# A change to a kernel

A Trainium2 kernel in raw Bass. Each change is traced through the code before it is run; then its result is given, and at the end why.

## The inputs

From the reference program:

~~~python
D_MODEL = 1024
BATCH = 1
SEQ = 256
DEPTH = 1
ML_HEADS = 4
ML_HEAD_DIM = 256
ML_W = ML_HEADS * ML_HEAD_DIM
ML_CHUNK = 64
SC_W = D_MODEL
CONV_K = 3
SB_HEADS = 16
SB_HEAD_DIM = 64
SB_W = SB_HEADS * SB_HEAD_DIM
SB_BLOCK = 128
N_BRANCH = 3
D_FF = 4 * D_MODEL
EPS = 1e-6
SPLIT_SIZES = (ML_W, ML_W, ML_W, ML_W, ML_HEADS, ML_HEADS,
               SC_W, SC_W, SC_W,
               SB_W, SB_W, SB_W,
               D_MODEL, D_MODEL, D_MODEL)
N_IN = sum(SPLIT_SIZES)
LRU_WIDTH = D_MODEL // 4
LRU_BLOCKS = 4
LRU_BLOCK_W = LRU_WIDTH // LRU_BLOCKS
LRU_CONV = 4
LRU_C = 8.0
GLA_HEADS = 4
GLA_DV = (D_MODEL // 4) // GLA_HEADS
GLA_DK = GLA_DV // 2
GLA_GATE_RANK = 16
GLA_TAU = 16.0
GLA_CHUNK = 64
MOBA_HEADS = 8
MOBA_DH = (D_MODEL // 2) // MOBA_HEADS
MOBA_BLOCK = 256
MOBA_TOPK = 3
MOBA_Q_CHUNK = 128
REL_BUCKETS = 32
REL_MAX_DIST = 128
D_FF_2 = -(-8 * D_MODEL // (3 * 256)) * 256
GLA_QK_W = GLA_HEADS * GLA_DK
GLA_V_W = GLA_HEADS * GLA_DV
RMS_EPS = 1e-6
def setup_inputs(seed=0):
    out = dict(first_inputs(seed))
    for name, value in second_inputs(seed + 1).items():
        if name != "x":
            out[name + "_2"] = value
    return out
def setup_inputs(seed=0):
    import zlib
    import numpy as np
    out = dict(_drawn_inputs(seed))
    spreads = {}
    factors = {'ml_norm_g': 4.042,
     'post_mix_norm_2': 3.472,
     'pre_ffn_norm_2': 3.398,
     'post_ffn_norm_2': 17.692,
     'lru_conv_b_2': 2.773,
     'lru_ba_2': 64.0,
     'lru_bx_2': 58.444,
     'gla_gate_b_2': 8.0,
     'gla_norm_2': 5.184,
     'rel_bias_2': 2.998}
    for name, (base, spread) in spreads.items():
        noise = np.random.default_rng([zlib.crc32(name.encode()), seed]).standard_normal(out[name].shape)
        drawn = base * np.exp(spread * noise) if base else spread * noise
        out[name] = __import__('jax').numpy.asarray(drawn.astype(out[name].dtype))
    for name, factor in factors.items():
        out[name] = (out[name] * factor).astype(out[name].dtype)
    return out
~~~

## The kernel

This version passes the check below. Parts that the changes do not touch are left out, as marked.

~~~python
from contextlib import ExitStack
import concourse.bass as bass
import concourse.mybir as mybir
F32 = mybir.dt.float32
F32R = mybir.dt.float32r
ALU = mybir.AluOpType
ACT = mybir.ActivationFunctionType
AX = mybir.AxisListType
P = 128
T = 256
TT = T // P
D = 1024
KD = D // P
NG = 512
UK = 4
# ... lines 16 to 45 left out
STORES = ((0, NG), (NG, 3 * NG // 2), (3 * NG // 2, D))
LANDS, PARTS = 3, 3
# ... lines 48 to 121 left out
_rest = {"0": plain_units("down0"), "1": plain_units("down1")}
# ... lines 123 to 129 left out
FIRST_U, LAST_U = {}, {}
for _u, (_n, _k, _m) in enumerate(UNITS):
    FIRST_U.setdefault(GROUPS[_n][0], _u)
    LAST_U[GROUPS[_n][0]] = _u
NU = len(UNITS)
TILES_APART = {LAST_U["mix0"]: (), LAST_U["mix1"]: (LAST_U["mix0"], LAST_U["mix1"]),
               LAST_U["dn1"] - 1: (), LAST_U["dn1"]: (LAST_U["dn1"] - 1, LAST_U["dn1"])}
ORDER = [("mix0", 0), ("mix1", 0), ("mix0", 1), ("mix1", 1), ("dn0", 0), ("dn0", 1), ("dn1", 0), ("dn1", 1)]
# ... lines 138 to 147 left out
def whole(name):
    return name in BY_TURNS or name[:2] == "up" or name[:2] == "gu" and name != "gu0"
# ... lines 150 to 159 left out
SB0 = LAST_U["sbv1"] + 1
# ... lines 161 to 164 left out
B2 = FIRST_U["lru"]
def build(nc, dram, out):
# ... lines 167 to 193 left out
    land = sb("land", [P, LANDS, UK, NG], side="right")
# ... lines 195 to 326 left out
    tab_out, copies_out, bias_in, stored = (sem(n) for n in ("tab_out", "copies_out", "bias_in", "stored"))
# ... lines 328 to 380 left out
    SUM_AT = {LAST_U[name]: i for i, name in enumerate(SUMMED)}
    block = ctx.enter_context(nc.Block())
    @block.sync
    def _(sp):
        for t in range(TT):
            sp.dma_start(x_tok[:, t, :], dram["x"][t * P:(t + 1) * P, :]).then_inc(x_in[t], 16)
            if t == 0:
                sp.dma_start(lead[:, :], dram["lead"]).then_inc(lead_in, 16)
        def load(u):
            n, k, m = UNITS[u]
            _, weight, segs, *_ = GROUPS[n]
            if u >= LANDS:
                sp.wait_ge(lo_ready, u - LANDS + 1)
            at = 0
            if u == 0:
                (col, w), = segs
                for half, sem_of in enumerate((half_in, landed[0])):
                    ks = slice(half * UK // 2, (half + 1) * UK // 2)
                    sp.dma_start(land[:, 0, ks, :], weights[weight][ks.start * P:ks.stop * P, col:col + w].rearrange(
                        "(k p) n -> p k n", p=P)).then_inc(sem_of, 16)
                return
            if u in PAIR_AT:
                stage, i = pair_of(u)
                k, s, src = (4 if stage == "down" else 2) * i, u % LANDS, weights[weight]
                for i, (c0, c1) in enumerate(((NG, D), (0, NG))):
                    sp.dma_start(land[:, s, i, :], src[k * P:(k + 1) * P, c0:c1]).then_inc(landed[s], 16)
                sp.dma_start(land[:, s, 2:4, :].rearrange("p a n -> p (a n)"),
                             src[(k + 1) * P:(k + 2) * P, :]).then_inc(landed[s], 16)
                return
            if GROUPS[n][0][:2] in ("do", "dn"):
                (col, w), = segs
                for i, tile, count in runs(u):
                    sp.dma_start(land[:, u % LANDS, i:i + count, :],
                                 weights[weight][tile * P:(tile + count) * P, col:col + w].rearrange(
                                     "(k p) n -> p k n", p=P)).then_inc(landed[u % LANDS], 16)
                return
            for i, (col, w) in enumerate(segs):
                src = weights[weight if isinstance(weight, str) else weight[i]]
                sp.dma_start(land[:, u % LANDS, 0:m, at:at + w],
                             src[k * P:(k + m) * P, col:col + w].rearrange("(k p) n -> p k n", p=P)
                             ).then_inc(landed[u % LANDS], 16)
                at += w
        for u in range(NU):
            load(u)
            if u == 2:
                sp.dma_start(con[:, :], dram["con"]).then_inc(ones_in, 16)
                sp.dma_start(w_if[:], dram["w_in"][:, C_IF:C_IF + 2 * ML_H].rearrange(
                    "(k p) n -> p k n", p=P)).then_inc(small_in, 16)
                sp.dma_start(hot[:], dram["hot"]).then_inc(small_in, 16)
                sp.dma_start(sel[:], dram["sel"]).then_inc(small_in, 16)
                sp.dma_start(rel33[0:BUCKETS, :], dram["rel_bias_2"]).then_inc(small_in, 16)
            if u == 5:
                sp.wait_ge(tab_ready, 1)
                sp.dma_start(by_distance.rearrange("a (h j) -> (a h) j", h=MB_H), tab[:]).then_inc(tab_out, 16)
            if u == SB0:
                sp.wait_ge(tab_out, 16)
                sp.dma_start(by_query, by_distance.to_broadcast([P, MB_H * 2 * T])).then_inc(copies_out, 16)
            if u == FIRST_U["up1"]:
                sp.wait_ge(turn_lo, TURN_AT["merged"] + 4)
                sp.wait_ge(turn_hi, TURN_AT["merged"] + 4)
                sp.dma_start(gain_a[:], dram["norm_final_g"].to_broadcast([P, D])).then_inc(gain_in, 16)
            if u == B2 + 4:
                sp.wait_ge(factor_ready, 1)
                sp.dma_start(gw2[:], dram["gla_gate_w2_2"]).then_inc(late_in, 16)
                for i, name in enumerate(("lru_wa_2", "lru_wx_2")):
                    for c in range(LC):
                        sp.dma_start(wab[:, i, c, :], dram[name][2 * c:2 * c + 2].rearrange("b i j -> (b i) j")
                                     ).then_inc(late_in, 16)
            if u == B2 + 5:
                sp.dma_start(gain_b[:], dram["post_mix_norm_2"].to_broadcast([P, D])).then_inc(gain_in, 16)
            if u == B2 + 9:
                sp.wait_ge(copies_out, 16)
                row = MB_H * 2 * T - 1
                sp.dma_start(bias[:, :, 0:P], bass.AP(by_query.tensor, T - 1, [[row, P], [2 * T, MB_H], [1, P]])
                             ).then_inc(bias_in, 16)
                sp.dma_start(bias[:, :, P:3 * P],
                             bass.AP(by_query.tensor, T - 1 - P, [[row, P], [2 * T, MB_H], [1, T]])
                             ).then_inc(bias_in, 16)
            if u == FIRST_U["dn0"]:
                sp.wait_ge(gained, 4)
                sp.dma_start(gain_b[:], dram["post_ffn_norm_2"].to_broadcast([P, D])).then_inc(gain_in, 16)
        for t in range(TT):
            for i, (c0, c1) in enumerate(STORES):
                sp.wait_ge(x_part, TT * len(PIECES) + len(STORES) * t + i + 1)
                sp.dma_start(out[t * P:(t + 1) * P, c0:c1], x_tok[:, t, c0:c1]).then_inc(stored, 16)
        sp.wait_ge(stored, 16 * TT * len(STORES))
    LATE = 16 * (1 + 2 * LC)
    @block.tensor
    def _(pe):
        mm = nc.tensor.matmul
        def lhs_of(act):
            return {"xT": (xT_hi, xT_lo), "ysbT": (ysbT_hi, ysbT_lo), "ymlT": (ymlT_hi, ymlT_lo),
                    "yscT": (yscT_hi, yscT_lo), "aT": (aT_hi, aT_lo), "y2T": (y2T_hi, y2T_lo),
                    "a2T": (a2T_hi, a2T_lo), "mT": (ysbT_hi, ysbT_lo)}[act]
        def turned_ready(stage, tiles):
            pairs = (tiles + 1) // 2
            pe.wait_ge(turn_lo, TURN_AT[stage] + (min(2 * pairs, pairs + 2) if stage == "h4" else pairs))
        def wait_operand(name, act, k1):
            if act == "xT":
                turned_ready("h2" if name[:2] == "up" else
                             "h4" if name[:2] == "gu" else
                             "h3" if B2 <= FIRST_U[name] < FIRST_U["mix0"] else "x", k1)
            elif act == "mT":
                turned_ready("merged", k1)
            elif act == "ysbT":
                pe.wait_ge(sb_y, k1)
            elif act == "ymlT":
                turned_ready("yml", k1)
            elif act == "yscT":
                pe.wait_ge(ysc_lo, (k1 + 3) // 4)
            elif act == "aT":
                pe.wait_ge(a_lo, (k1 + 3) // 4)
            elif act == "a2T":
                pe.wait_ge(act2_lo, k1 // 2)
            elif k1 <= 2 * LC:
                pe.wait_ge(l_lo, 1)
                turned_ready("gla", 2)
            else:
                pe.wait_ge(mb_y, k1 - 4)
        def group_read(n):
            name = GROUPS[n][0]
            for eng, seen in (("act", read_act), ("dve", read_dve)):
                if eng in readers(name):
                    pe.wait_ge(seen, reads_before(n, eng))
            if name[:3] == "mix":
                pe.wait_ge(gained, 3 + int(name[3]))
        def product(u, between):
            n, k0, m = UNITS[u]
            name, _, _, kk, act, form = GROUPS[n]
            xh, xl = lhs_of(act)
            w, s = width(n), u % PARTS
            if k0 == 0 and n >= 2:
                group_read(n - 2)
            for k in range(m):
                if k == 0:
                    pe.wait_ge(lo_ready, u + 1)
                first, end = k0 + k == 0, k0 + k == kk - 1
                if k > 0:
                    between(u, k)
                if k % 2 == 0:
                    wait_operand(name, act, k0 + k + 2)
                if form == "tok":
                    for t in range(TT):
                        to = acc[:, SIDE[n], t, 0:w]
                        ts = slice(t * P, (t + 1) * P)
                        mm(to, xh[:, k0 + k, ts], whi[:, s, k, 0:w], start=first, stop=False)
                        mm(to, xh[:, k0 + k, ts], wlo[:, s, k, 0:w], start=False, stop=False)
                        last = mm(to, xl[:, k0 + k, ts], whi[:, s, k, 0:w], start=False, stop=end)
                else:
                    for c in range(w // P):
                        to = acc[:, SIDE[n], c // 2, (c % 2) * T:(c % 2 + 1) * T]
                        cs = slice(c * P, (c + 1) * P)
                        mm(to, whi[:, s, k, cs], xh[:, k0 + k, :], start=first and c % 2 == 0, stop=False,
                           skip_group_check=True)
                        mm(to, whi[:, s, k, cs], xl[:, k0 + k, :], start=False, stop=False,
                           skip_group_check=True)
                        last = mm(to, wlo[:, s, k, cs], xh[:, k0 + k, :], start=False, stop=end,
                                  skip_group_check=True)
            last.then_inc(units_done, 1)
        def whole_product(u, between):
            n, k0, m = UNITS[u]
# ... lines 542 to 579 left out
        def down_product(u, between):
# ... lines 581 to 586 left out
            if u == LAST_U["dn0"]:
# ... lines 588 to 703 left out
        def first_gated(u, between):
# ... lines 705 to 725 left out
            for k in range(m):
                if k == 0 and first_unit:
                    pe.wait_ge(half_lo, 2)
                elif k == (m // 2 if first_unit else 0):
# ... lines 730 to 828 left out
        def mb_turn(p):
# ... lines 830 to 832 left out
            elif p <= 2:
# ... lines 834 to 887 left out
        def gla_values():
            pe.wait_ge(g_state, 1)
            pe.wait_ge(g_atm, 1)
            for t in range(TT):
                to = M[3][:, t * GD:(t + 1) * GD]
                for i in range(2):
                    n = 2 * t + i
                    o = GLA_CHUNK * i
                    mm(to[o:o + GLA_CHUNK, :], qd[:, n * GLA_CHUNK:(n + 1) * GLA_CHUNK], gstate[:, n, :],
                       start=True, stop=False, skip_group_check=True)
                for h in range(GLA_H):
                    hs = slice(h * GLA_DV, (h + 1) * GLA_DV)
                    last = mm(to[:, hs], gattn[:, h, t, :], gv[:, t, hs], start=False, stop=True,
                              skip_group_check=True)
            last.then_inc(g_o, 1)
        def lru_gates():
            pe.wait_ge(l_conv, 1)
            pe.wait_ge(late_in, LATE)
            pe.wait_ge(row_ready, 2)
            for i in range(2):
                for c in range(LC):
                    for b in range(2):
                        bs = slice(64 * b, 64 * b + 64)
                        last = mm(M[2 * i + b][bs, c * T:(c + 1) * T], wab[bs, i, c, :], lw[bs, 0, c, :],
                                  start=True, stop=True)
            last.then_inc(l_gates, 1)
        def warm(times):
            for _ in range(times):
                mm(acc[:, 1, 1, :], ymlT_hi[:, 0, 0:P], ymlT_hi[:, 0:2, :].rearrange("p a b -> p (a b)"), start=True,
                   stop=True)
        def first_turn():
            for t in range(TT):
                pe.wait_ge(x_in[t], 16)
                for k in range(KD):
                    last = nc.tensor.transpose(M[k // 2][:, (k % 2 * TT + t) * P:(k % 2 * TT + t + 1) * P],
                                               x_tok[:, t, k * P:(k + 1) * P], ident)
                    if t == TT - 1 and k % 2 == 1:
                        last.then_inc(turned, 1)
                if t == 0:
                    warm(4)
        pe.wait_ge(heat_set, 1)
        warm(7)
        pe.wait_ge(lead_in, 16)
        first_turn()
        def between(u, k):
            if k == 1 and u - SB0 in range(2, SB_H + 1, 2):
                sb_turn(u - SB0 - 2)
                sb_turn(u - SB0 - 1)
            if (u, k) == (LAST_U["pml1"], 2):
                pe.wait_ge(read_dve, reads_before(G_AT["pml0"], "dve"))
                turn("merged", tok, half=0)
            if (u, k) == (FIRST_U["out0"], 2):
                pe.wait_ge(read_dve, reads_before(G_AT["pml1"], "dve"))
                turn("merged", tok, half=1)
            if (u, k) == (LAST_U["out1"], 2):
                pe.wait_ge(read_dve, reads_before(G_AT["out0"], "dve"))
                turn("h2", x_tok, half=0)
            if (u, k) == (FIRST_U["up0"], 2):
                pe.wait_ge(read_dve, reads_before(G_AT["out1"], "dve"))
                turn("h2", x_tok, half=1)
            if (u, k) == (LAST_U["down1"], 2):
                pe.wait_ge(xg_ready, 1)
                turn("h3", tok, half=0)
            if (u, k) == (B2, 2):
                pe.wait_ge(xg_ready, 2)
                turn("h3", tok, half=1)
            if (u, k) == (2, 2):
                pe.wait_ge(ones_in, 16)
                spread(0, "x")
            if (u, k) == (B2 + 1, 3):
                spread(1, "h3")
            if (u, k) == (FIRST_U["gu0"], 2):
                pe.wait_ge(x_part, TT * len(PIECES))
                turn("h4", x_tok, half=1)
            if (u, k) == (FIRST_U["gu0"] + 1, 2):
                spread(2, "h4")
            if (u, k) == (B2 + 4, 4):
                gla_rank()
            if (u, k) == (B2 + 5, 2):
                gla_gate()
            if (u, k) == (B2 + 9, 2):
                gla_scores()
            if (u, k) == (B2 + 10, 2):
                gla_additions()
            if (u, k) == (B2 + 11, 2):
                gla_values()
            if (u, k) == (B2 + 12, 4):
                pe.wait_ge(g_y, 1)
                turn("gla", tok, 0, 3)
            if (u, k) == (B2 + 11, 4):
                mb_scores(0)
            if (u, k) == (B2 + 12, 2):
                mb_scores(1)
            if (u, k) == (B2 + 13, 2):
                mb_turn(0)
            if (u, k) == (B2 + 13, 4):
                mb_values(0)
            if (u, k) == (B2 + 14, 1):
                mb_turn(1)
            if (u, k) == (B2 + 14, 2):
                mb_scores(2)
            if (u, k) == (B2 + 14, 3):
                mb_values(1)
            if (u, k) == (B2 + 14, 4):
                mb_scores(3)
            if (u, k) == (B2 + 15, 2):
                mb_turn(2)
            if (u, k) == (B2 + 15, 4):
                mb_values(2)
            if (u, k) == (B2 + 16, 1):
                mb_turn(3)
            if (u, k) == (B2 + 17, 1):
                mb_values(3)
        for u in range(NU):
            name = GROUPS[UNITS[u][0]][0]
            first_k = UNITS[u][1] == 0
            if name == "gu0" and first_k:
                turn_tiles()
            if u in TILES_APART:
                last = tile_product(u, 0)
                if u != LAST_U["dn1"] - 1:
                    last.then_inc(tile_done, 1)
                for v in TILES_APART[u]:
                    tile_product(v, 1).then_inc(units_done, 1)
            elif u in PAIR_AT:
                pair_product(u)
            elif name[:4] == "down" or name[:2] == "dn":
                down_product(u, between)
            elif whole(name):
                whole_product(u, between)
            elif name == "gu0":
                first_gated(u, between)
            elif u < 2:
                first_product(u)
            else:
                product(u, between)
            if u == 1:
                pe.wait_ge(small_in, 64)
                pe.wait_ge(pool_set, 1)
                pe.wait_ge(turn_lo, KD // 2)
                mm(M[1][0:MB_H, :], rel33[:, :], hot[:, :], start=True, stop=True).then_inc(tab_done, 1)
            if u == U_IF:
                if_gates()
            if u == U_IF + 6:
                if_cols()
            i = u - SB0
            if i % 2 == 0 and 2 <= i <= SB_H:
                sb_values(i - 2)
            if i % 2 == 0 and 0 <= i < SB_H:
                sb_scores(i)
# ... lines 1038 to 1051 left out
    def _(act):
# ... lines 1053 to 1059 left out
        def split(u):
            if u >= NU:
                return
            n, k, m = UNITS[u]
            w = width(n)
            act.wait_ge(landed[u % LANDS], land_count(u))
            if u >= PARTS:
                act.wait_ge(units_done, u - PARTS + 1)
            if u in PAIR_AT:
                activate(whi[:, u % PARTS, 1:4, :], land[:, u % LANDS, 1:4, :], ACT.Copy).then_inc(hi_ready, 1)
                return
            activate(whi[:, u % PARTS, 0:m, 0:w], land[:, u % LANDS, 0:m, 0:w], ACT.Copy).then_inc(hi_ready, 1)
# ... lines 1072 to 1105 left out
        def product_done(name):
            act.wait_ge(units_done, LAST_U[name] + 1)
        def tile_square(name, t):
            if t == 0 and name != "dn0":
                act.wait_ge(tile_done, {"mix0": 1, "mix1": 2, "dn1": 3}[name])
# ... lines 1111 to 1260 left out
        activate(whi[:, 0, UK // 2:, :], land[:, 0, UK // 2:, :], ACT.Copy).then_inc(hi_ready, 1)
        turn_split("x", xT_hi, only=(3,))
        act.wait_ge(landed[1], land_count(1))
        activate(whi[:, 1, 0:UK // 2, :], land[:, 1, 0:UK // 2, :], ACT.Copy).then_inc(second_hi, 1)
        activate(whi[:, 1, UK // 2:, :], land[:, 1, UK // 2:, :], ACT.Copy).then_inc(hi_ready, 1)
        for u in range(NU):
            n = UNITS[u][0]
            name = GROUPS[n][0]
            ends = u == LAST_U[name]
            if u == FIRST_U["out0"]:
                turn_split("merged", ysbT_hi, half=1)
            if u == FIRST_U["up0"]:
# ... lines 1273 to 1278 left out
            if u == FIRST_U["gu0"]:
                tile_splits()
                split(u + 1)
# ... lines 1282 to 1299 left out
            if u == LAST_U["down1"]:
                turn_split("h3", xT_hi, half=0)
            if u != LAST_U["mix1"]:
                split(u + 2)
# ... lines 1304 to 1306 left out
            if u > 0 and u - 1 == LAST_U[before] and before[:2] == "up":
                up_leading(before)
            if u > 0 and u - 1 == LAST_U[before] and before[:2] == "gu":
# ... lines 1310 to 1327 left out
            if u == LAST_U["pml1"]:
                turn_split("merged", ysbT_hi, half=0)
            if u == LAST_U["out1"]:
# ... lines 1331 to 1333 left out
            if u == LAST_U["down1"]:
# ... lines 1335 to 1352 left out
            if u - 1 in (LAST_U["mlo0"], LAST_U["mlo1"]):
                j = int(u - 1 > LAST_U["mlo0"])
# ... lines 1355 to 1390 left out
            if u == FIRST_U["psb0"]:
# ... lines 1392 to 1438 left out
            if ends and name == "mix1":
                tile_square("mix1", 0)
                tile_root("mix1", 0)
                tile_square("mix0", 1)
                tile_square("mix1", 1)
                tile_root("mix1", 1)
            if u in (FIRST_U["mix0"] + 1, FIRST_U["dn0"] + 3):
# ... lines 1446 to 1464 left out
    def _(dve):
# ... lines 1466 to 1471 left out
        def split(u):
            if u >= NU:
                return
            n, k, m = UNITS[u]
            w = width(n)
            if u in PAIR_AT:
                pair_split(u)
                return
            dve.wait_ge(hi_ready, u + 1)
            dve.wait_ge(landed[u % LANDS], land_count(u))
            v.tensor_tensor(wlo[:, u % PARTS, 0:m, 0:w], land[:, u % LANDS, 0:m, 0:w],
                            whi[:, u % PARTS, 0:m, 0:w].bitcast(F32), ALU.subtract).then_inc(lo_ready, 1)
        def pair_split(u):
# ... lines 1485 to 1488 left out
            link(v.tensor_tensor(wsum[:, 0:2, :], land[:, s, 0, :].unsqueeze(1).to_broadcast([P, 2, NG]),
                                 land[:, s, 1:4:2, :], ALU.subtract))
            link(v.tensor_tensor(wsum[:, 2, :], land[:, s, 3, :], wsum[:, 0, :], ALU.subtract))
            v.tensor_tensor(wsum[:, 3, :], land[:, s, 2, :], wsum[:, 2, :], ALU.subtract).then_inc(wsum_made, 1)
# ... lines 1493 to 1495 left out
            v.tensor_tensor(wlo[:, u % PARTS, 1:4, :], land[:, s, 1:4, :], whi[:, u % PARTS, 1:4, :].bitcast(F32),
# ... lines 1497 to 1547 left out
        def half_split(u, half):
# ... lines 1549 to 1551 left out
            v.tensor_tensor(wlo[:, u % PARTS, ks, :], land[:, u % LANDS, ks, :], whi[:, u % PARTS, ks, :].bitcast(F32),
# ... lines 1553 to 1583 left out
        def product_done(name):
            dve.wait_ge(units_done, LAST_U[name] + 1)
# ... lines 1586 to 1804 left out
            j = 4 if name[:3] == "mix" else 6
            dve.wait_ge(bank_squared, ORDER.index((name, t)) + 1)
            v.tensor_scalar(mean_sq[:, j, t:t + 1], squares[:, j, 0, t:t + 1], EPS, None,
                            ALU.add).then_inc(mean_ready, 1)
        def tile_inverse(j, t):
            i = t if j == 4 else TT + t
            dve.wait_ge(root_ready, i + 1)
            link(v.reciprocal(rstd[:, j, t:t + 1], root[:, i:i + 1]))
        def residual(j, t, pieces):
            dve.wait_ge(gained, ORDER.index(("mix1" if j == 4 else "dn1", t)) + 1)
            for c0, c1 in pieces:
                v.scalar_tensor_tensor(out=x_tok[:, t, c0:c1], in0=mixed[:, t, c0:c1], scalar=rstd[:, j, t:t + 1],
                                       in1=x_tok[:, t, c0:c1], op0=ALU.mult, op1=ALU.add).then_inc(x_part, 1)
        link(v.memset(one_row[:, :], 1.0))
        dve.wait_ge(lead_in, 16)
        dve.wait_ge(half_in, 16)
        v.tensor_copy(whi[:, 0, 0:UK // 2, :], land[:, 0, 0:UK // 2, :]).then_inc(half_hi, 1)
        turn_split("x", xT_hi, xT_lo, only=(0,))
        dve.wait_ge(half_hi, 1)
        v.tensor_tensor(wlo[:, 0, 0:UK // 2, :], land[:, 0, 0:UK // 2, :], whi[:, 0, 0:UK // 2, :].bitcast(F32),
                        ALU.subtract).then_inc(half_lo, 1)
        turn_split("x", xT_hi, xT_lo, only=(1,))
        dve.wait_ge(hi_ready, 1)
        dve.wait_ge(landed[0], land_count(0))
        v.tensor_tensor(wlo[:, 0, UK // 2:, :], land[:, 0, UK // 2:, :], whi[:, 0, UK // 2:, :].bitcast(F32),
                        ALU.subtract).then_inc(lo_ready, 1)
        turn_split("x", xT_hi, xT_lo, half=1)
        split(1)
        for u in range(NU):
            n = UNITS[u][0]
            name = GROUPS[n][0]
            ends = u == LAST_U[name]
            flat = acc[:, SIDE[n]].rearrange("p a b -> p (a b)")
            if u == FIRST_U["out0"]:
                turn_split("merged", ysbT_hi, ysbT_lo, half=1)
            if u == FIRST_U["up0"]:
                turn_split("h2", xT_hi, xT_lo, half=1)
            if u == B2:
                turn_split("h3", xT_hi, xT_lo, half=1)
                make_diag(1, 3)
            if u == FIRST_U["gu0"]:
                tile_splits()
                for t in range(TT):
                    residual(4, t, PIECES[2:])
                half_split(u, 1)
                turn_split("h4", xT_hi, xT_lo, half=1)
                split(u + 1)
                make_diag(2, 5)
            if u - SB0 in range(3, SB_H + 2, 2):
                sb_result(u - SB0 - 3)
            if u - SB0 in range(1, SB_H, 2):
                sb_products(u - SB0 - 1)
                sb_products(u - SB0)
            if u == B2 + 2:
                lru_conv()
            if u == B2 + 8:
                gla_scaled()
            if u == B2 + 4:
                lru_gate_arg()
            if u == B2 + 9:
                gla_keys()
            if u == B2 + 10:
                gla_states()
            if u + 1 in PAIR_AT:
                wsum_rest(PAIR_AT[u + 1])
            if u == PAIR_U[PAIRS - 1] + 1:
                part_sums()
            if u == PAIR_U[-1] + 1:
                part_sums2()
            if u == PAIR_U[-1] + 2:
                part_rest2()
            if u == LAST_U["down1"]:
                turn_split("h3", xT_hi, xT_lo, half=0)
            if u == LAST_U["mix0"]:
                half_split(u + 2, 0)
            elif u not in (B2 + 13, B2 + 14, LAST_U["mix1"], LAST_U["down1"]):
                split(u + 2)
            if u == 0:
                dve.wait_ge(if_hi, 1)
                for i in range(2):
                    last = v.tensor_tensor(w_if_lo[:, :, i], w_if[:, :, i * ML_H:(i + 1) * ML_H].unsqueeze(2).to_broadcast(
                        [P, KD, 8, ML_H]), w_if_hi[:, :, i].bitcast(F32), ALU.subtract)
                last.then_inc(if_lo, 1)
            if u == 0:
                make_diag(0, 0)
            if u == LAST_U["pml1"]:
                turn_split("merged", ysbT_hi, ysbT_lo, half=0)
            if u == LAST_U["out1"]:
                turn_split("h2", xT_hi, xT_lo, half=0)
            if u == 1:
                take_row(0)
                dve.wait_ge(row_ready, 1)
                v.tensor_tensor(row_sq[:, :], row[:, :], row[:, :], ALU.mult)
            if u == B2 + 1:
                take_row(1)
            if u == FIRST_U["gu0"] + 1:
                take_row(2)
            if u - 1 in [LAST_U[f"up{i}"] for i in range(D_FF // NG - 1)]:
                relu_rest(GROUPS[UNITS[u - 1][0]][0])
            if u - 1 in SUM_AT:
                asum_sums(SUM_AT[u - 1])
            if u - 2 in SUM_AT:
                asum_rest(SUM_AT[u - 2])
            if u == PAIR_U[PAIRS - 1] + 1:
                part_rest()
            if u - 1 in [LAST_U[f"gu{i}"] for i in range(D_FF2 // GU)]:
                act2_rest(GROUPS[UNITS[u - 1][0]][0])
            if u == U_IF + 1:
                dve.wait_ge(if_done, 1)
                for i, (to, extra) in enumerate(((i_row, e_row), (f_row, negm_row))):
                    at = 8 * ML_H * i
                    v.tensor_reduce(to[:, :], M[3][at:at + ML_H, :].rearrange("p (a t) -> p t a", a=2), AX.X, ALU.add)
                    last = v.tensor_copy(extra[:, :], M[3][2 * 8 * ML_H + at:2 * 8 * ML_H + at + ML_H, 0:T])
                link(last)
                for to, extra in ((i_row, e_row), (f_row, negm_row)):
                    last = v.tensor_tensor(to[:, :], to[:, :], extra[:, :], ALU.add)
                link(last)
                for to in (i_row, f_row):
                    last = v.tensor_tensor(to[:, :], to[:, :], row[0:ML_H, :], ALU.mult)
                link(last)
                v.tensor_scalar(i_row[:, :], i_row[:, :], b_if[:, 0:1], None, ALU.add)
                v.tensor_scalar(f_row[:, :], f_row[:, :], b_if[:, 1:2], None, ALU.add).then_inc(rows_ready, 1)
            if u == U_IF + 4:
                dve.wait_ge(e_ready, 1)
                link(v.scalar_tensor_tensor(out=f_row[:, :], in0=f_row[:, :], scalar=0.0, in1=e_row[:, :],
                                            op0=ALU.min, op1=ALU.subtract))
                link(v.tensor_tensor_scan(bm_row[:, :], one_row[:, :], f_row[:, :], 0.0, ALU.mult, ALU.add))
                link(v.tensor_tensor(i_row[:, :], i_row[:, :], bm_row[:, :], ALU.subtract))
                link(v.tensor_tensor_scan(negm_row[:, :], i_row[:, :], i_row[:, :], 0.0, ALU.max, ALU.max))
                link(v.tensor_tensor(bm_row[:, :], bm_row[:, :], negm_row[:, :], ALU.add))
                v.tensor_scalar(negm_row[:, :], negm_row[:, :], -1.0, None, ALU.mult).then_inc(scans_ready, 1)
            if u == U_IF + 6:
                dve.wait_ge(cols_turned, 1)
                v.tensor_copy(c_col[:].rearrange("p t h -> p (t h)"), M[2][:, 0:TT * ML_H]).then_inc(c_ready, 1)
            i = u - SB0
            if i == 0:
                dve.wait_ge(tab_out, 16)
                v.memset(renew[:, :], 0.0)
                v.memset(sbw1[:, :, 3 * P:], 1.0).then_inc(sb_set, 1)
                dve.wait_ge(sb_set, 1)
                v.memset(renew[:, P - 1:P], 1.0).then_inc(sb_set, 1)
            i = u - ML0
            if 0 <= i < ML_H:
                ml_products(i)
            if 1 <= i <= ML_H:
                ml_result(i - 1)
            if ends and name[:3] in ("sbq", "sbk", "mlq", "mlk"):
                j = int(name[3])
                to = {"sbq": sbqT, "sbk": sbkT, "mlq": mlqT, "mlk": mlkT}[name[:3]]
                by = {"sbq": SB_D ** -0.5, "mlk": ML_D ** -0.5}.get(name[:3], 1.0)
                to = to[:, 4 * j:4 * j + 4, :]
# ... lines 1956 to 2031 left out
            if ends and name[:4] == "down":
# ... lines 2033 to 2037 left out
                if j == 1:
                    split(u + 2)
# ... lines 2040 to 2051 left out
            if u == FIRST_U["pml0"]:
# ... lines 2053 to 2075 left out
                lru_rest()
            if u == B2 + 14:
                mb_logits(2)
                split(u + 2)
                mb_rest(1)
                mb_inverse(2)
                mb_logits(3)
            if u == B2 + 15:
                mb_inverse(3)
                mb_rest(2)
            if u == B2 + 17:
                mb_rest(3)
            if ends and name in ("mqk0", "mqk1", "gqk", "gv", "gout", "lru"):
                product_done(name)
                if name == "lru":
                    dve.wait_ge(row_ready, 2)
                if name[:3] == "mqk":
                    qk = mbqk[:, int(name[3])]
                    v.scalar_tensor_tensor(out=qk[:, 0:2], in0=acc[:, SIDE[n], 0, :].rearrange("p (a b) -> p a b", b=T),
                                           scalar=MB_D ** -0.5, in1=along(2), op0=ALU.mult, op1=ALU.mult)
                    last = v.tensor_tensor(qk[:, 2:4], acc[:, SIDE[n], 1, :].rearrange("p (a b) -> p a b", b=T),
                                           along(2), ALU.mult)
                elif name == "gqk":
                    last = v.tensor_tensor(gqk[:], acc[:, SIDE[n], 0, :].rearrange("p (a b) -> p a b", b=T), along(2),
                                           ALU.mult)
                elif name == "lru":
                    last = v.tensor_tensor(lruT[:, :, LRU_TAPS - 1:], flat.rearrange("p (a b) -> p a b", b=T),
                                           along(4), ALU.mult)
                else:
                    to = {"gv": gv, "gout": gout}[name]
                    for t in range(TT):
                        last = v.tensor_scalar(to[:, t, :], acc[:, SIDE[n], t, 0:width(n)], factor3[:, t:t + 1], None,
                                               ALU.mult)
                last.then_inc(read_dve, 1)
            if u == B2 + 13:
                mb_rest(0)
                split(u + 2)
            if ends and name == "mix0":
                tile_mean("mix0", 0)
                tile_gain("mix0", 0)
            if ends and name == "mix1":
                tile_gain("mix1", 0)
                tile_inverse(4, 0)
                residual(4, 0, PIECES[:2])
                tile_mean("mix0", 1)
                tile_gain("mix0", 1)
                tile_gain("mix1", 1)
                tile_inverse(4, 1)
                residual(4, 1, PIECES[:2])
            if ends and name == "dn0":
                for t in range(TT):
                    tile_mean("dn0", t)
                    tile_gain("dn0", t)
            if ends and name == "dn1":
                for t in range(TT):
                    tile_gain("dn1", t)
                    tile_inverse(6, t)
                    residual(6, t, STORES)
            if ends and name[:2] == "gu":
                j = int(name[2:])
                product_done(name)
                if j == 0:
                    dve.wait_ge(row_ready, 3)
                a, b = act2[:, j % 2], up2[:, j % 2]
                dve.wait_ge(rest_out, D_FF // NG + j + 1)
                if whole(name):
                    link(v.tensor_tensor(a, banks(name)[:, 0:2, 0:T], a, ALU.add))
                    v.tensor_tensor(a, a, along(2), ALU.mult).then_inc(gate2_ready, 1)
                    v.tensor_tensor(b, banks(name)[:, 2:4, 0:T], b, ALU.add).then_inc(read_dve, 1)
                else:
                    if j >= 2:
                        dve.wait_ge(act2_hi, j - 1)
                    v.tensor_tensor(a, acc[:, SIDE[n], 0, :].rearrange("p (a b) -> p a b", b=T), along(2),
                                    ALU.mult).then_inc(gate2_ready, 1)
                dve.wait_ge(sig2_ready, j + 1)
                if whole(name):
                    dve.wait_ge(read_dve, reads_before(n, "dve"))
                    link(v.tensor_tensor(a, a, sig2[:, j % 2], ALU.mult))
                else:
                    v.tensor_tensor(a, a, sig2[:, j % 2], ALU.mult).then_inc(read_dve, 1)
                    dve.wait_ge(read_dve, reads_before(n, "dve"))
                v.tensor_tensor(a, a, b, ALU.mult).then_inc(act2_ready, 1)
    @block.gpsimd
    def _(pool):
        g = nc.gpsimd
        steps = [0]
        def link(ins):
            steps[0] += 1
            ins.then_inc(pool_step, 1)
            pool.wait_ge(pool_step, steps[0])
        signalled = {}
        def signal(ins, to):
            signalled[to] = signalled.get(to, 0) + 1
            ins.then_inc(to, 1)
            pool.wait_ge(to, signalled[to])
        def inverse_root(j, squares_done):
            for half, (seen, count) in enumerate(squares_done):
                pool.wait_ge(seen, count)
                if half == 0:
                    link(g.tensor_scalar(mean_sq[:, j, :], squares[:, j, 0, :], EPS, None, ALU.add))
                else:
                    link(g.tensor_tensor(mean_sq[:, j, :], mean_sq[:, j, :], squares[:, j, half, :], ALU.add))
            signal(g.tensor_tensor(rstd[:, j, :], mean_sq[:, j, :], mhalf[:].to_broadcast([P, TT]),
                                   ALU.pow), rstd_ready)
        def keep(view, above, free=1, fill=0.0):
            w = view.rearrange("p (a c) -> p a c", c=P)[:, 0:3:2, :]
            return g.affine_select(out=w, in_=w, pattern=[[0, 2], [free, P]], compare_op=above, fill=fill, base=0,
                                   channel_multiplier=-free)
        signal(g.memset(ymlT_hi[:, 0:2, :].bitcast(F32), 1.0), heat_set)
        link(g.memset(mhalf[:], -0.5))
        signal(g.memset(rel33[BUCKETS:BUCKETS + 1, :], 1.0), pool_set)
        inverse_root(0, [(sq_act, 1)])
        link(g.memset(sel_r[:].bitcast(F32), 0.0))
        link(g.memset(m_parts[:].bitcast(F32), 0.0))
        pool.wait_ge(small_in, 64)
        for at in (0, SPLIT_AT):
            link(g.tensor_copy(sel_r[at:at + ML_H, :], sel[:, :]))
        pool.wait_ge(scans_ready, 1)
        link(g.tensor_copy(m_parts[0:ML_H, :], negm_row[:, :]))
        signal(g.tensor_tensor(m_parts[SPLIT_AT:SPLIT_AT + ML_H, :], negm_row[:, :],
                               m_parts[0:ML_H, :].bitcast(F32), ALU.subtract), m_split)
        for h in range(SB_H):
            pool.wait_ge(sb_sig, h + 1)
            signal(keep(sbw[:, h % 2], ALU.is_gt, -1, 1.0), sb_kept)
            signal(keep(sba[:, h % 2], ALU.is_gt, -1), sb_kept)
        for h in range(ML_H):
            pool.wait_ge(ml_w, h + 1)
            signal(keep(sba[:, h % 2], ALU.is_ge), ml_wm)
        pool.wait_ge(ml_ss, ML_H)
        link(g.tensor_scalar(ml_ms[:], ml_sq[:], 1.0 / ML_D, EPS, ALU.mult, ALU.add))
        signal(g.tensor_tensor(ml_rstd[:].rearrange("p t h -> p (t h)"), ml_ms[:].rearrange("p t h -> p (t h)"),
                               mhalf[:].to_broadcast([P, TT * ML_H]), ALU.pow), ml_rs)
        inverse_root(1, [(sq_act, 2), (sq_act, 3)])
        signal(g.tensor_tensor(up_scale[:, :], rstd[:, 1, :], rstd[:, 1, :], ALU.mult), up_scaled)
        inverse_root(2, [(sq_act, 4), (sq_act, 6)])
        pool.wait_ge(sq_act, 7)
        ms = mean_sq[:, 3, :]
        link(g.tensor_tensor(ms, squares[:, 3, 0, :], squares[:, 3, 1, :], ALU.add))
        for _ in range(2):
            link(g.tensor_tensor(ms, ms, rstd[:, 2, :], ALU.mult))
        link(g.tensor_scalar(ms, ms, EPS, None, ALU.add))
        signal(g.tensor_tensor(rstd[:, 3, :], ms, mhalf[:].to_broadcast([P, TT]), ALU.pow), rstd_ready)
        signal(g.tensor_tensor(factor3[:, :], rstd[:, 2, :], rstd[:, 3, :], ALU.mult), factor_ready)
        link(g.memset(gnew, 1.0))
        link(g.memset(gnew.rearrange("p (n c) -> p n c", c=GLA_CHUNK)[:, :, 0:1], 0.0))
        link(g.memset(lruT[:, :, 0:LRU_TAPS - 1], 0.0))
        signal(g.memset(gstate[:], 0.0), g_sets)
        pool.wait_ge(g_atc, 1)
        link(g.affine_select(out=gattn[:], in_=gattn[:], pattern=[[0, GLA_H], [0, TT], [1, P]],
                             compare_op=ALU.is_ge, fill=0.0, base=0, channel_multiplier=-1))
        signal(g.memset(gattn[0:GLA_CHUNK, :, :, GLA_CHUNK:P], 0.0), g_atm)
        pool.wait_ge(g_oss, 1)
        link(g.tensor_scalar(gss[:, 1, :], gss[:, 0, :], 1.0 / GLA_DV, EPS, ALU.mult, ALU.add))
        signal(g.tensor_tensor(gss[:, 2, :], gss[:, 1, :], mhalf[:].to_broadcast([P, TT * GLA_H]),
                               ALU.pow), g_rs)
        inverse_root(5, [(sq_act, 8), (sq_act, 9)])
        signal(g.tensor_scalar(dn_scale[:, :], rstd[:, 5, :], D ** -0.5, None, ALU.mult), dn_scaled)
    ctx.close()
INPUTS = ["x", "norm_mix_g", "w_in", "b_if", "ml_norm_g", "conv_w", "w_ml_proj", "w_sc_proj", "w_sb_proj",
          "w_out", "norm_mlp_g", "w_up", "w_down", "norm_final_g", "pre_mix_norm_2", "post_mix_norm_2",
          "pre_ffn_norm_2", "post_ffn_norm_2", "w_in_2", "w_out_2", "lru_conv_w_2", "lru_conv_b_2",
          "lru_wa_2", "lru_ba_2", "lru_wx_2", "lru_bx_2", "lru_lambda_2", "gla_gate_w2_2", "gla_gate_b_2",
          "gla_norm_2", "rel_bias_2", "w_ffn_gate_2", "w_ffn_up_2", "w_ffn_down_2"]
def constants():
    import numpy as np
    con = np.zeros((P, K_END), np.float32)
    con[:, K_TRI:K_TRI + P] = -np.tril(np.ones((P, P)))
    con[:, K_ONES:K_ONES + P] = -1.0
    sel = np.repeat(np.eye(ML_H), P, axis=1).astype(np.float32)
    hot = np.zeros((BUCKETS + 1, 2 * T), np.float32)
    exact = BUCKETS // 2
    for j in range(2 * T):
        n = T - 1 - j
        if n < 0:
            hot[BUCKETS, j] = MASKED
            continue
        far = exact + int(np.float32(np.log(np.float32(max(n, 1) / exact))) / np.float32(np.log(128 / exact))
                          * np.float32(BUCKETS - exact))
        hot[n if n < exact else min(far, BUCKETS - 1), j] = 1.0
    return {"con": con, "sel": sel, "hot": hot}
def kernel(**inputs):
    import numpy as np
    import concourse.bacc as bacc
    from concourse.bass_utils import run_bass_kernel_spmd
# ... lines 2260 to 2267 left out
    for name in INPUTS:
# ... lines 2269 to 2273 left out
        elif name != "rel_bias_2":
# ... lines 2275 to 2282 left out
~~~

## The check

Each version is built for the chip and then run in the instruction-level simulator with its race detector on. The run must end, and the outputs must be finite and agree with the reference within bounds. A version can fail by a data race, a semaphore race, a deadlock, NaN or inf, wrong values, a read of memory that it has not written, or a refusal by the build. The simulator fills memory that was never written with NaN and refuses most reads of bytes that still belong to an earlier tile.

## Change 1, to the kernel above

~~~diff
--- before.py
+++ after.py
@@ -463,7 +463,7 @@
             for i, (c0, c1) in enumerate(STORES):
                 sp.wait_ge(x_part, TT * len(PIECES) + len(STORES) * t + i + 1)
                 sp.dma_start(out[t * P:(t + 1) * P, c0:c1], x_tok[:, t, c0:c1]).then_inc(stored, 16)
-        sp.wait_ge(stored, 16 * TT * len(STORES))
+        sp.wait_ge(stored, 16 * TT * len(STORES) + 16)
     LATE = 16 * (1 + 2 * LC)
     @block.tensor
     def _(pe):
@@ -2182,6 +2182,8 @@
             return g.affine_select(out=w, in_=w, pattern=[[0, 2], [free, P]], compare_op=above, fill=fill, base=0,
                                    channel_multiplier=-free)
         signal(g.memset(ymlT_hi[:, 0:2, :].bitcast(F32), 1.0), heat_set)
+        pool.wait_ge(stored, 16)
+        g.dma_start(land[:, 0, 0, :], land[:, 1, 0, :], accum_op=ALU.add).then_inc(stored, 16)
         link(g.memset(mhalf[:], -0.5))
         signal(g.memset(rel33[BUCKETS:BUCKETS + 1, :], 1.0), pool_set)
         inverse_root(0, [(sq_act, 1)])
~~~

### Trace

1. Hunk 1 changes the last wait on the sync queue from `16 * TT * len(STORES)` to that plus 16; it touches semaphore `stored`. Hunk 2 puts two lines in the gpsimd block after the `heat_set` memset: a wait `pool.wait_ge(stored, 16)`, and an accumulating DMA from `land[:, 1, 0, :]` into `land[:, 0, 0, :]` that adds 16 to `stored`. Shapes are [128, 512] fp32 on both sides.

2. Counts. TT = 2 and `STORES` has three entries, so the stores add 6 × 16 = 96. The old wait is 96; the new one is 112. The added DMA gives the missing 16, so the total agrees if the DMA is issued.

3. Who raises `stored` first? Printed increments are the six output stores, `.then_inc(stored, 16)`, at the end of the sync block, and the new DMA itself, which stands behind its own wait. The name is created in the `tab_out, copies_out, bias_in, stored` line. So gpsimd can pass `wait_ge(stored, 16)` only after the first output store has completed.

4. What does the first output store need? The sync queue is in order: `for u in range(NU): load(u)` comes first, with its waits, then `sp.wait_ge(x_part, TT * len(PIECES) + 1)`. The loads from u = 3 on wait `lo_ready >= u - LANDS + 1`, so u = 3 needs `lo_ready >= 1`. These continue up to the last unit of dn1.

5. What stands behind the new wait on gpsimd? The memset of `mhalf`, then `signal(g.memset(rel33[BUCKETS:BUCKETS + 1, :], 1.0), pool_set)`, then `inverse_root(0, ...)` and everything else. The gpsimd queue is strict FIFO and a wait blocks its sequencer, so `pool_set` stays 0 until `stored` reaches 16.

6. Does anything on the path to the stores need `pool_set`? In the tensor block, `if u == 1:` holds `pe.wait_ge(pool_set, 1)` before the matmul that increments `tab_done`. The tensor queue thus stops after unit 1's product. `units_done` stays at about 2 at most, and unit 2's product is never issued.

7. Can the sync queue still reach the stores? By hand: scalar `split(u)` waits, for u >= PARTS = 3, `units_done >= u - 2`. Unit 3 needs 1 and unit 4 needs 2, which can be met; unit 5 needs 3, which cannot. So `hi_ready` never reaches 6 and vector `split(5)`, waiting `hi_ready >= 6`, never raises `lo_ready` to 6. Sync at u = 8 needs `lo_ready >= 6` and stops, if not sooner. At u = 5 it also waits `tab_ready`, whose source is not printed but which plausibly follows `tab_done`. In either case the final store loop is not reached.

8. Is there another route to `stored >= 16`? The output stores wait on `x_part`, which `residual` raises after `gained`, in units mix1 and dn1, far past unit 5. `row_ready`, `rstd_ready` and the later `m_split`, `sb_kept` also come from behind gpsimd's wait. No printed line raises `stored` early.

9. The ring is closed: gpsimd waits on `stored`; `stored` waits on sync's stores; sync waits on `lo_ready`; that waits on scalar and `units_done`; the tensor engine waits on `pool_set`; gpsimd raises it only behind its wait. Each member is a plain semaphore wait that holds on every schedule.

10. Is the new DMA legal? Accumulate during DMA belongs to the gpsimd path, as the Trainium skill's DMA page says, and both sides are SBUF fp32 with matching shapes and 128 partitions. Nothing there suggests a refusal by the build.

11. Would the DMA race with anything? Its operands, `land` slots 0 and 1, are refilled by sync loads and read by scalar and vector splits. By the time the first output store has completed, every load has been issued, but no direct wait in gpsimd names `landed` or the split counters. The first store's `x_part` wait follows work on all units, so the splits are behind it. Also, `stored` receives increments from stores in flight beside this DMA, though the wait for 112 is the full sum. The wait for 16, however, comes while six stores may be in flight: store 1's partial counts mixed with store 2's can reach 16, since DMAs finish per engine and the skill warns of two DMAs in flight sharing one semaphore. That would be a semaphore race, but execution has to get there first.

12. Does it? Stores are issued only after all units, and step 9 stops the run near units 2 to 8. So the mixed increments of step 11 are never produced, and the DMA is never issued. A static check of increments could see the mixture, but a run stops with the engines waiting. The heat-set signal before the wait and the warm matmuls still run, so there is early progress, then a stop.

13. Weighing: the ring through `pool_set` is certain on every schedule; the shared `stored` count is only reachable past it. Forecast: the run hangs, with gpsimd on `stored`, the tensor engine on `pool_set`, and sync stopped among its loads.

Verdict before the run: it deadlocks (chance of passing: 2 in 100).

### Result

The version deadlocked.

~~~text
DeadlockException: Deadlock detected!
simulate(): machine quiescent with 8 timeline(s) still parked — deadlock:
  Core 0: PL waits for SP, SP waits for ACT, ACT waits for PE, PE waits for PL.
  Core 0: PL is stuck at I-8878 (DMACopy, kernel.py:2186): stored (Sem112) is 0 and must be >= 16. SP I-438 (DMACopy, kernel.py:465) would add 16, but comes 213 instructions after I-71, where SP is stuck; 6 more instructions would add to it.
  Core 0: SP is stuck at I-71 (DMACopy, kernel.py:434): tab_ready (Sem146) is 0 and must be >= 1. ACT I-6209 (Activation, kernel.py:1327) would add 1, but ACT is stuck at it.
  Core 0: ACT is stuck at I-6209 (Activation, kernel.py:1327): tab_done (Sem145) is 0 and must be >= 1. PE I-597 (Matmult, kernel.py:1028) would add 1, but comes 1 instruction after I-596, where PE is stuck.
  Core 0: PE is stuck at I-596 (EventSemaphore, just before kernel.py:1028): pool_set (Sem147) is 0 and must be >= 1. PL I-8881 (Memset, kernel.py:2188) would add 1, but comes 2 instructions after I-8878, where PL is stuck.
  Core 0: DVE is stuck at I-7334 (TensorScalarPtr, kernel.py:1561): rstd_ready (Sem129) is 0 and must be >= 1. PL I-8886 (TensorTensor, kernel.py:2178) would add 1, but comes 6 instructions after I-8878, where PL is stuck; 4 more instructions would add to it.
~~~

## Trying a fix

Steps 5, 6 and 9 found it: PL holds at `stored` 0 of 16, so PE lacks `pool_set`, ACT `tab_done` and SP `tab_ready`, 213 instructions before its store. The wait belongs behind all gpsimd signals; step 11's mixed stores require 96 there, not 16.

~~~diff
--- before.py
+++ after.py
@@ -2183,6 +2183,4 @@
                                    channel_multiplier=-free)
         signal(g.memset(ymlT_hi[:, 0:2, :].bitcast(F32), 1.0), heat_set)
-        pool.wait_ge(stored, 16)
-        g.dma_start(land[:, 0, 0, :], land[:, 1, 0, :], accum_op=ALU.add).then_inc(stored, 16)
         link(g.memset(mhalf[:], -0.5))
         signal(g.memset(rel33[BUCKETS:BUCKETS + 1, :], 1.0), pool_set)
@@ -2233,4 +2231,6 @@
         inverse_root(5, [(sq_act, 8), (sq_act, 9)])
         signal(g.tensor_scalar(dn_scale[:, :], rstd[:, 5, :], D ** -0.5, None, ALU.mult), dn_scaled)
+        pool.wait_ge(stored, 16 * TT * len(STORES))
+        g.dma_start(land[:, 0, 0, :], land[:, 1, 0, :], accum_op=ALU.add).then_inc(stored, 16)
     ctx.close()
 INPUTS = ["x", "norm_mix_g", "w_in", "b_if", "ml_norm_g", "conv_w", "w_ml_proj", "w_sc_proj", "w_sb_proj",
~~~

Every gpsimd signal now precedes the wait, so the stores can be reached. The wait counts all six stores, 96; the DMA's 16 is ordered after it and completes sync's 112. The last loads and splits of `land` precede `x_part` through `lo_ready` and `units_done`, so its bytes should be idle. The remaining risk is a left-out reader of `land` without such an edge, or a limit on the accumulating DMA, which has not yet run. Chance of passing: 88 in 100.

The patched version stopped with an error in the simulator.

~~~text
RuntimeError: Attempt to update semaphore #112 stored in software dma but it must start at 0 and instead its value is 96
~~~

### A second try, on top of the first

The first fault is gone: `stored` reached 96, so all six stores completed and gpsimd passed its wait. The run then shows a fault that the deadlock hid, and that the first patch kept. The DMA issued from gpsimd is a software DMA, and its semaphore must be 0 at its first use; the Trainium skill's page on DMA asks for a dedicated semaphore that starts at 0. Here `.then_inc(stored, 16)` meets 6 × 16 = 96, left by the sync queue's stores. Waiting behind any store makes `stored` nonzero, so no placement after the stores can use it. The repair must give the DMA a semaphore of its own, and sync must wait for 96 on `stored` and 16 on the new one.

~~~diff
--- before.py
+++ after.py
@@ -326,4 +326,5 @@
         sem(n) for n in ("lead_in", "small_in", "gain_in", "late_in"))
     tab_out, copies_out, bias_in, stored = (sem(n) for n in ("tab_out", "copies_out", "bias_in", "stored"))
+    land_added = sem("land_added")
     half_hi, half_lo = sem("half_hi"), sem("half_lo")
     half_out, conv_made = sem("half_out"), sem("conv_made")
@@ -464,5 +465,6 @@
                 sp.wait_ge(x_part, TT * len(PIECES) + len(STORES) * t + i + 1)
                 sp.dma_start(out[t * P:(t + 1) * P, c0:c1], x_tok[:, t, c0:c1]).then_inc(stored, 16)
-        sp.wait_ge(stored, 16 * TT * len(STORES) + 16)
+        sp.wait_ge(stored, 16 * TT * len(STORES))
+        sp.wait_ge(land_added, 16)
     LATE = 16 * (1 + 2 * LC)
     @block.tensor
@@ -2232,5 +2234,5 @@
         signal(g.tensor_scalar(dn_scale[:, :], rstd[:, 5, :], D ** -0.5, None, ALU.mult), dn_scaled)
         pool.wait_ge(stored, 16 * TT * len(STORES))
-        g.dma_start(land[:, 0, 0, :], land[:, 1, 0, :], accum_op=ALU.add).then_inc(stored, 16)
+        g.dma_start(land[:, 0, 0, :], land[:, 1, 0, :], accum_op=ALU.add).then_inc(land_added, 16)
     ctx.close()
 INPUTS = ["x", "norm_mix_g", "w_in", "b_if", "ml_norm_g", "conv_w", "w_ml_proj", "w_sc_proj", "w_sb_proj",
~~~

`land_added` starts at 0 and only the software DMA raises it, to 16, which sync awaits after its old wait for 96. gpsimd still waits for all six stores, so no count mixes. One more semaphore is needed, and the left-out lines might hold its number against a limit, though that is unlikely. The accumulating DMA's accesses to `land` are now executed for the first time; their order rests on the chain through `x_part` and `stored`. Chance of passing: 88 in 100.

The patched version passed the check.

The run confirms that no cycle is left and that a software DMA with `land_added` to itself is accepted; it was not run on a chip. The patch cures both faults. The patch gives up sharing `stored`, the sum of 112, and a start beside the later stores: the add now follows all six. No printed line reads the added bytes afterwards, so the outputs do not test them. The chain from the splits of `land` to `x_part` runs partly through left-out lines, such as those that raise `gained`; the race detector reported nothing on it.

## Why change 1 failed

The deciding rule, from the code and the first message: an engine's instructions after an unmet wait do not issue, so a wait may not stand ahead of a signal that its own producer needs. Before the change, only gpsimd's own earlier memsets stood ahead of `pool_set`. A chip would hang too (not run).

The second rule comes from the second run: a semaphore that software DMAs update must be at 0 when the first of them uses it. Before the change `stored` had only the sync queue's stores to count, so the rule did not bear on it.

The trace in hindsight. The forecast was right. Steps 3, 5 and 6 decided it: `stored` can rise only once stores are issued, and `pool_set` lies behind the new wait. Step 3 is too strong in "only after the first output store has completed": as step 11 says, partial counts of several stores can reach 16 before that. The deadlock needs only that no store is issued.

Step 9 is false in "sync waits on `lo_ready`; that waits on scalar and `units_done`". SP stops at `tab_ready`, which ACT fails to raise because it waits for `tab_done`. Step 7 had named that wait and guessed that its source, which is left out, follows `tab_done`; the message confirms it. Its `lo_ready >= 6` at u = 8 is computed correctly but never reached, since the u = 5 wait comes first.

Step 8's claim about `row_ready` rested on left-out lines. Its "in units mix1 and dn1" is incomplete: `residual` also runs at the first unit of gu0, which is likewise far past the stop.

Steps 2 and 10 checked the total and the legality of the DMA, but not the start value of its semaphore; the build did not refuse it, and the simulator did once the deadlock was gone. The mixed counts on `stored` in step 11 were not reached; the patched version waits for the full 96 there.

To carry over. When a wait is added to an engine's queue, list what that queue signals later, and follow the wait's producer back through every queue to see whether it needs one of those signals. When a DMA is added on the gpsimd queue, check also that its semaphore is at 0 when a software DMA first uses it, with no count left there by DMAs of another queue.
